# A change to a kernel

A Trainium2 kernel in raw Bass. Each change is traced through the code before it is run; then its result is given, and at the end why.

## The inputs

From the reference program:

~~~python
D_MODEL = 1024
BATCH = 1
SEQ = 512
DEPTH = 2
DEC_BATCH = 1
DEC_SEQ = 32
PAST_LEN = 256
CHUNK = 64
HEAD_DIM = 64
N_HEADS_A = 8
N_HEADS_B = 8
WIDTH_A = N_HEADS_A * HEAD_DIM
WIDTH_B = N_HEADS_B * HEAD_DIM
MIX_WIDTH = WIDTH_A + WIDTH_B
IDX_HEADS = 8
IDX_DIM = 64
TOPK_MAX = 256
Q_BLOCK = 128
N_BUCKETS = 32
T5_MAX_DISTANCE = 128
D_FF = 2816
CONV_WIDTH = 3
EPS = 1e-6
PROJ_SPLITS = (WIDTH_A, WIDTH_A, WIDTH_A, WIDTH_B, WIDTH_B, WIDTH_B, IDX_HEADS * IDX_DIM, IDX_DIM, IDX_HEADS)
PROJ_WIDTH = 3 * WIDTH_A + 3 * WIDTH_B + IDX_HEADS * IDX_DIM + IDX_DIM + IDX_HEADS
kernel_name = "hybrid_stickbreaking_dsa_convffn_step"
_drawn_inputs = setup_inputs
def setup_inputs(seed: int = 0) -> dict:
    key = jax.random.key(seed)
    ks = jax.random.split(key, 20)
    f32 = jnp.float32
    nrm = lambda k, shape, s=1.0: jax.random.normal(k, shape, f32) * s
    return {
        "x_prompt": nrm(ks[0], (BATCH, SEQ, D_MODEL)),
        "x_sample": nrm(ks[1], (DEC_BATCH, DEC_SEQ, D_MODEL)),
        "cache_a_k": nrm(ks[2], (DEPTH, DEC_BATCH, PAST_LEN, N_HEADS_A, HEAD_DIM)),
        "cache_a_v": nrm(ks[3], (DEPTH, DEC_BATCH, PAST_LEN, N_HEADS_A, HEAD_DIM)),
        "cache_b_k": nrm(ks[4], (DEPTH, DEC_BATCH, PAST_LEN, N_HEADS_B, HEAD_DIM)),
        "cache_b_v": nrm(ks[5], (DEPTH, DEC_BATCH, PAST_LEN, N_HEADS_B, HEAD_DIM)),
        "cache_idx_k": nrm(ks[6], (DEPTH, DEC_BATCH, PAST_LEN, IDX_DIM)),
        "state_ffn_conv": nrm(ks[7], (DEPTH, DEC_BATCH, CONV_WIDTH - 1, 2 * D_FF)),
        "rel_bias": nrm(ks[8], (N_BUCKETS, N_HEADS_B), 0.5),
        "norm1": 1.0 + nrm(ks[9], (DEPTH, D_MODEL), 0.01),
        "w_in": nrm(ks[10], (DEPTH, D_MODEL, PROJ_WIDTH), D_MODEL ** -0.5),
        "q_norm": 1.0 + nrm(ks[11], (DEPTH, HEAD_DIM), 0.01),
        "k_norm": 1.0 + nrm(ks[12], (DEPTH, HEAD_DIM), 0.01),
        "w_out": nrm(ks[13], (DEPTH, MIX_WIDTH, D_MODEL), MIX_WIDTH ** -0.5),
        "norm2": 1.0 + nrm(ks[14], (DEPTH, D_MODEL), 0.01),
        "w_up": nrm(ks[15], (DEPTH, D_MODEL, 2 * D_FF), D_MODEL ** -0.5),
        "conv_w": nrm(ks[16], (DEPTH, CONV_WIDTH, 2 * D_FF), CONV_WIDTH ** -0.5),
        "conv_b": nrm(ks[17], (DEPTH, 2 * D_FF), 0.01),
        "w_down": nrm(ks[18], (DEPTH, D_FF, D_MODEL), D_FF ** -0.5),
    }
def setup_inputs(seed=0):
    import zlib
    import numpy as np
    out = dict(_drawn_inputs(seed))
    spreads = {}
    factors = {'q_norm': 8.0, 'k_norm': 6.074, 'norm2': 3.924, 'conv_b': 4.445}
    for name, (base, spread) in spreads.items():
        noise = np.random.default_rng([zlib.crc32(name.encode()), seed]).standard_normal(out[name].shape)
        drawn = base * np.exp(spread * noise) if base else spread * noise
        out[name] = __import__('jax').numpy.asarray(drawn.astype(out[name].dtype))
    for name, factor in factors.items():
        out[name] = (out[name] * factor).astype(out[name].dtype)
    return out
~~~

## The kernel

This version passes the check below. Parts that the changes do not touch are left out, as marked.

~~~python
from contextlib import ExitStack
import math
import numpy as np
import concourse.bass as bass
from concourse import mybir
F32 = mybir.dt.float32
F32R = mybir.dt.float32r
BF16 = mybir.dt.bfloat16
ALU = mybir.AluOpType
ACT = mybir.ActivationFunctionType
P = 128
DM, SEQ, DEPTH, DEC, PAST = 1024, 512, 2, 32, 256
CHUNK, HD, NH, IDX_HEADS = 64, 64, 8, 8
DFF = 2816
EPS = 1e-6
N_BUCKETS, T5_MAX = 32, 128
TOK = SEQ + DEC
HALF = TOK // 2
KT = DM // P
PAIRS = NH // 2
QB = SEQ // P
KS = PAST + DEC
SKB = 3
TOPK_P = min(256, SEQ // 4)
TOPK_S = min(256, (PAST + DEC) // 4)
FT = DFF // P
PARTS = [8, 8, FT - 16]
UFT = 2 * FT
BIG = float(2.0 ** 100)
OUTSIDE = -3.0e38
TAKEN = -3.35e38
TAKEN_MAX = -3.2e38
EARLY = 3
AHEAD = KT - 2
X_CHUNKS = 4
LINE = 640
REL0 = 511
ZCAP = 40.0
COLS = [SEQ - c * P for c in range(QB)]
WOFF = [sum((b + 1) * P for b in range(c)) for c in range(QB + 1)]
def t5_bucket_of(rel):
    half, exact = N_BUCKETS // 2, N_BUCKETS // 4
    base = half if rel > 0 else 0
    n = abs(rel)
    if n < exact:
        return base + n
    large = exact + int(np.float32(np.log(np.float32(n / exact)) / np.float32(math.log(T5_MAX / exact)))
                        * np.float32(half - exact))
    return base + min(large, half - 1)
def constants():
    k, q = np.arange(P)[:, None], np.arange(P)[None, :]
    ident = (k == q)
    f = np.stack([ident, np.ones((P, P)), (k // HD == q // HD), (k + q == P - 1)]).astype(np.float32)
    neg = np.stack([-(k >= q).astype(np.float32), -np.ones((P, P))]).astype(np.float32)
    rep = (k % DEC == q % DEC) & (k < DEC)
    b = np.stack([ident, np.where(k >= q, -BIG, 0.0), rep]).astype(np.float32)
    hot = np.zeros((N_BUCKETS, LINE), np.float32)
    for r in range(LINE):
        hot[t5_bucket_of(r - REL0), r] = 1.0
    return f, neg, b, hot
class Events:
    def __init__(self, sem, keys, by=1):
        self.sem = sem
        self.nth = {k: (i + 1) * by for i, k in enumerate(keys)}
        assert len(self.nth) == len(keys) and keys
        self.per_layer = len(keys) * by
    def at(self, layer, key, this_layer=True):
        return layer * self.per_layer + (self.per_layer * this_layer + self.nth[key])
    def last(self, layer, key):
        return layer * self.per_layer + self.nth[key]
def product(kind, i):
    return [("G", kind, i, 0), ("G", kind, i, 1)]
B_TILES = [(h, b) for h in range(NH) for b in range(QB)] + [("s", 0), ("s", 1)]
# ... lines 74 to 77 left out
    def take():
        half = halves.pop(0)
        if half[3] == 1:
            leave.append(("E", *half[1:3]))
        return [half]
    def left():
        unit = leave.pop(0)
        if unit[1] in ("ak", "bv"):
            turn.append(("T", *unit[1:]))
        return [unit]
    def turned():
        return [turn.pop(0)] if turn else []
# ... lines 90 to 146 left out
def schedule():
# ... lines 148 to 175 left out
        last = part == len(PARTS) - 1
# ... lines 177 to 192 left out
    for st in s:
# ... lines 194 to 202 left out
    return units, out
def ring_before(i, n, slots, total=None):
    if i >= slots:
        return True, i - slots
    return False, max(j for j in range(n) if j % slots == i % slots)
def trunk(nc, io, out):
    units, steps = schedule()
    NU = len(units)
    unit_no = {u: n for n, u in enumerate(units)}
    RAW, SPLIT = 2, 2
# ... lines 213 to 221 left out
    with ctx:
        def sb(name, shape, dt=F32):
            return ctx.enter_context(nc.sbuf_tensor(name, shape, dt))
        def sem(name):
            return ctx.enter_context(nc.semaphore(name))
# ... lines 227 to 229 left out
        with ExitStack() as early:
            def eb(name, shape, dt=F32):
                return early.enter_context(nc.sbuf_tensor(name, shape, dt))
# ... lines 233 to 235 left out
        with ExitStack() as pro:
            x_nat = pro.enter_context(nc.sbuf_tensor("x_nat", [P, QB, DM], F32))
            xs_nat = pro.enter_context(nc.sbuf_tensor("xs_nat", [DEC, DM], F32))
# ... lines 239 to 258 left out
        ident, ones, head_ones, anti = (cf[:, i, :] for i in range(4))
# ... lines 260 to 262 left out
        with ExitStack() as same:
            work = same.enter_context(nc.sbuf_tensor("work", [P, WOFF[QB]], F32))
        sp_lo = sb("sp_lo", [P, WOFF[QB]], F32R)
        wts = sb("wts", [P, WOFF[QB]])
        prob = sb("prob", [P, 2, SEQ])
# ... lines 268 to 270 left out
        sq = sb("sq", [P, 2, TOK])
        nraw = sb("nraw", [P, TOK])
        rows = sb("rows", [P, QB, P])
        rows_s = sb("rows_s", [DEC, P])
        iw_nat = sb("iw_nat", [P, QB + 1, IDX_HEADS])
        gains = sb("gains", [P, 2, KT])
        qk_gain = sb("qk_gain", [P, 2])
        par = sb("par", [P, 6, UFT])
        top8 = sb("top8", [P, QB - 1, 8])
        stat = sb("stat", [P, 4, 4])
        tails = sb("tails", [P, 4, UFT])
        par_nat = cache[0:UFT].rearrange("p a b -> p (a b)")[:, 0:6 * P].rearrange("p (a c) -> p a c", a=6)
        tail_nat = rows[0:UFT]
        one_c = sb("one_c", [P, 1])
        cr_f32 = wts[:, LINE:LINE + 2 * P].rearrange("p (a c) -> p a c", a=2)
        cb_f32 = work[:, LINE:LINE + 3 * P].rearrange("p (a c) -> p a c", a=3)
        U = TOK + 4
        ubuf = {"ua": work[:, 0:U], "ug": work[:, U:2 * U]}
        u_both = work[:, 0:2 * U].rearrange("p (k u) -> p k u", k=2)
        state_in = par[:, 4:6, :].rearrange("p s (k f) -> p f k s", k=2)
        tail_at = [tails[:, 2 * g:2 * g + 2, :].rearrange("p s (k f) -> p f k s", k=2) for g in range(2)]
        cbuf = {"ua": wts[:, 0:U - 2], "ug": wts[:, U:2 * U - 2]}
        g_ps = [ctx.enter_context(nc.psum_tensor(f"g_ps{i}", [P, 2, 512], F32)) for i in range(2)]
        a_pair = [ctx.enter_context(nc.psum_tensor(f"a_ps{i}", [P, 2, 512], F32)) for i in range(2)]
        a_ps = [a_pair[i // 2][:, i % 2, :] for i in range(4)]
        slots = g_ps + a_pair
        def gslot(key):
            return slots[slot_of[key]]
        line_dram = nc.dram_tensor("bias_line", (NH, LINE), F32, kind="Internal").ap()
        def ev(name, keys, by=1):
            return Events(sem(name), keys, by)
        loaded = [ev(f"loaded{i}", [n for n in range(NU) if n % RAW == i], 16) for i in range(RAW)]
        hi_done = ev("hi_done", list(range(NU)))
        lo_done = ev("lo_done", list(range(NU)))
        g_full = ev("g_full", ends)
        g_free = [ev(f"g_free{i}", slot_uses[i]) for i in range(4)]
        par_in = ev("par_in", ["p"], 16 * 5)
        gains_in = ev("gains_in", ["g"], 32)
        cache_in = {k: ev("cache_in_" + k, ["k"], 32 if k == "i" else 16) for k in "abi"}
        vcache_in = {k: ev("vcache_in_" + k, ["v"], 16) for k in "ab"}
        x_keys = [st for st in steps if st[0] == "X"]
        x_split = ev("x_split", x_keys)
        x_new = ev("x_new", [("wo", m) for m in range(KT)] + [("wd", m) for m in range(3 * KT)])
# ... lines 314 to 316 left out
        sqx_done = ev("sqx_done", [("R", 1), ("R", 2)])
        r_full = ev("r_full", [st for st in steps if st[0] == "R"])
        v_done = ev("v_done", norms)
        y_done = ev("y_done", norms)
        r_done = ev("r_done", norms)
        e_done = ev("e_done", [st for st in steps if st[0] == "E"])
# ... lines 323 to 326 left out
        kc_done = ev("kc_done", ["i", "a", "b"])
        IB = QB + 1
        itiles = [(p, e, b) for p in range(PAIRS) for e in range(2) for b in range(1, IB)]
        def score_of(b):
            if b == QB:
                return score[0:DEC, WOFF[QB] - P:]
            return score[:, WOFF[b] - P:WOFF[b + 1] - P]
        i_full = ev("i_full", itiles)
        i_relu = ev("i_relu", itiles)
        i_add = ev("i_add", itiles)
        tk_done = ev("tk_done", ["p", "s"])
        heads = list(range(NH))
        az_full = ev("az_full", heads + ["s"])
        a_min = ev("a_min", [(h, j) for h in heads for j in (1, 2, 0)] + [("s", 0), ("s", 1)])
        a_ln = ev("a_ln", [(h, j) for h in heads for j in (1, 2, 0)] + [("s", 0), ("s", 1)])
        z_keys = [(h, j) for h in heads for j in (1, 2, 0)]
        s_hi = ev("s_hi", z_keys)
        s_lo = ev("s_lo", [(h, j) for h in heads for j in (1, 2)])
        s_lo0 = ev("s_lo0", heads)
        a_sp = ev("a_sp", [(h, j) for h in heads for j in (1, 2, 0)] + [("s", 0), ("s", 1)])
        as_full = ev("as_full", heads + ["s"])
        a_w = ev("a_w", heads + ["s"])
        o_full = ev("o_full", [("a", h) for h in heads] + [("a", "s")] + [("b", h) for h in heads] + [("b", "s")])
        o_out = ev("o_out", [("a", h) for h in heads] + [("a", "s")] + [("b", h) for h in heads] + [("b", "s")])
        btiles = B_TILES
        bl_full = ev("bl_full", btiles)
        b_max = ev("b_max", btiles)
        b_exp = ev("b_exp", btiles)
        b_rcp = ev("b_rcp", btiles)
        b_nrm = ev("b_nrm", btiles)
        bt_full = ev("bt_full", btiles)
        bt_out = ev("bt_out", btiles)
        o_hi = ev("o_hi", list(range(KT)))
        o_split = ev("o_split", list(range(KT)))
        c_tap = ev("c_tap", [(n, f) for f in range(FT) for n in ("ua", "ug")])
        c_done = ev("c_done", [(n, f) for f in range(FT) for n in ("ua", "ug")])
        silu = ev("silu", list(range(FT)))
        a_prod = ev("a_prod", list(range(FT)))
        a_hi = ev("a_hi", list(range(FT)))
        a_lo = ev("a_lo", list(range(FT)))
        tail_nat_done = ev("tail_nat_done", ["t"])
        tail_out = ev("tail_out", ["t"], 64)
        spacer = sem("spacer")
        pro_in = sem("pro_in")
        pro_x = [sem(f"pro_x{i}") for i in range(X_CHUNKS)]
        pro_bias = sem("pro_bias")
        pro_line = sem("pro_line")
        pro_set = sem("pro_set")
        pro_turn = sem("pro_turn")
        pro_turned = sem("pro_turned")
        bias_tiles = [(strip[:, h, :], SEQ) for h in range(NH)] + [(bias_s[:, g, :], KS) for g in range(2)]
# ... lines 378 to 382 left out
        def gview(key, parts=P):
            return gslot(key)[0:parts, :, 0:HALF]
        def halves(ap):
            return ap.rearrange("p (a b) -> p a b", a=2)
        def unit_shape(n):
            kind, i = units[n]
            if kind == "ik":
                return KT, HD + IDX_HEADS
            if kind == "wd":
                return PARTS[i // KT], P
            return KT, P
        def unit_source(l, n):
# ... lines 395 to 405 left out
            else:
                W = NH * HD
# ... lines 408 to 413 left out
        def q_slot(kind, p):
            return q_use.index((kind, p)) % 2
        def k_slot(kind, p):
            return k_use.index((kind, p)) % 2
        def rows_source(kind, p):
            if (kind, p) == ("bv", PAIRS - 1):
                return prob_f(0)
            if kind in ("av", "bv"):
                return (nraw, vb)[p % 2][:]
            return k_t[:, k_slot(kind, p), :]
        def z_view(c):
            bank, off = [(0, 0), (1, 0), (2, 0), (1, COLS[1])][c]
            return a_ps[bank][:, off:off + COLS[c]]
        def w_view(t, c):
            off = [0, 512, 1024, 512 + COLS[1]][c]
            return t[:, off:off + COLS[c]]
        ZB = [(0, 512), (512, 512), (1024, 256)]
        SPLIT_W = [512, COLS[1], 256]
        sp_hi = act_hi[:, PAIRS:KT, :].rearrange("p a b -> p (a b)")
        def prob_f(j):
            return prob[:].rearrange("p a b -> p (a b)")[:, 0:TOK] if j % 2 == 0 else nraw[:]
        sq_keys = list(sq_done.nth)
        def sq_slot(key):
            return sq[:, sq_keys.index(key) % 2, :]
        def turn_ps(i):
            return (a_ps[2], a_ps[3], g_ps[0][:, 0, :], g_ps[1][:, 0, :])[i % 4]
        def x_high(act, which, j):
            act.activation(prob_f(j), x_t[:, j, :], ACT.Copy, scale=gains[:, which - 1, j:j + 1])
            act.drain()
            act.activation(h_hi[:, j, :], prob_f(j), ACT.Copy).then_inc(xg_done.sem, 1)
        def x_low(pool, j):
            pool.tensor_tensor(h_lo[:, j, :], prob_f(j), h_hi[:, j, :].bitcast(F32), ALU.subtract).then_inc(x_split.sem, 1)
        def squares(dve, j):
            part, total = sq[:, 0, :], sq[:, 1, :]
            if j == 0:
                dve.tensor_tensor(total, x_t[:, 0, :], x_t[:, 0, :], ALU.mult)
            else:
                dve.tensor_tensor(part, x_t[:, j, :], x_t[:, j, :], ALU.mult)
                dve.drain()
                dve.tensor_tensor(total, total, part, ALU.add)
            dve.drain()
            if j == KT - 1:
                dve.sem_inc(sqx_done.sem, 1)
        def x_low(pool, j):
            pool.tensor_tensor(h_lo[:, j, :], prob_f(j), h_hi[:, j, :].bitcast(F32), ALU.subtract).then_inc(x_split.sem, 1)
        def freed(eng, key):
            eng.sem_inc(g_free[slot_of[key]].sem, 1)
        row_keys = list(rows_out.nth)
        def prev_rows(eng, l, kind, p):
            i = row_keys.index((kind, p) if kind != "ik" else ("ik",))
            if i:
                eng.wait_ge(rows_out.sem, rows_out.at(l, row_keys[i - 1]))
            else:
                eng.wait_ge(tail_out.sem, tail_out.last(l, "t"))
        def idx_shape(b):
            return (b * P, (b + 1) * P, P) if b < QB else (SEQ, KS, DEC)
        def b_width(t):
            return KS if t[0] == "s" else (t[1] + 1) * P
        o_keys = list(o_full.nth)
        def o_high(j):
            return act_lo[:, (j + KT // 2) % KT, :]
        def f_place(f):
            part = 0
            while f >= PARTS[part]:
                f -= PARTS[part]
                part += 1
            return part, f
        def v_product(pe, l, w, h):
            p = h // 2
            if h == 0:
                pe.wait_ge(t_done.sem, t_done.at(l, ("T", w + "v", PAIRS - 1)))
            key = o_keys[o_keys.index((w, h)) - 1]
            if o_keys.index((w, h)):
                pe.wait_ge(o_out.sem, o_out.at(l, key))
            for c in range(QB):
                mm = pe.matmul(a_ps[3][:, c * P:SEQ], v_nat[:, c, p * P:(p + 1) * P], w_view(wts, c), start=(c == 0), stop=(c == QB - 1), skip_group_check=True)
            mm.then_inc(o_full.sem, 1)
        def user_done(eng, l, kind, p, now=True):
            def w(e, key):
                eng.wait_ge(e.sem, e.at(l, key, now))
# ... lines 494 to 505 left out
        def q_free(eng, l, kind, p):
            same, m = ring_before(q_use.index((kind, p)), len(q_use), 2)
            user_done(eng, l, *q_use[m], now=same)
        def k_free(eng, l, kind, p):
            same, m = ring_before(k_use.index((kind, p)), len(k_use), 2)
            user_done(eng, l, *k_use[m], now=same)
        def topk_rounds(dve, l):
            prompt = [(P, score_of(b), excl[:, WOFF[b]:WOFF[b + 1]]) for b in range(1, QB)]
            sample = [(DEC, score_of(QB), excl_s[:])]
            dve.wait_ge(bl_full.sem, bl_full.last(l, ("s", 1)))
            for b in range(1, QB):
                dve.memset(score_of(b)[0:CHUNK, b * P + CHUNK:(b + 1) * P], OUTSIDE)
# ... lines 518 to 533 left out
        def o_evac(dve, l, w, h):
            dve.wait_ge(o_full.sem, o_full.at(l, (w, h)))
            if (w, h) == ("a", 0):
                dve.wait_ge(g_full.sem, g_full.last(l, ("G", "wd", 3 * KT - 1)))
            t0 = 0 if w == "a" else PAIRS
            if h == "s":
                for e in range(2):
                    r = slice(e * HD, (e + 1) * HD)
                    src = a_ps[3][r, 0:PAIRS * 64].rearrange("p (t e q) -> p t e q", t=PAIRS, e=2)[:, :, e, :]
                    dve.tensor_copy(o_t[r, t0:t0 + PAIRS, SEQ:TOK], src)
            else:
                r = slice((h % 2) * HD, (h % 2 + 1) * HD)
                dve.tensor_copy(o_t[r, t0 + h // 2, 0:SEQ], a_ps[3][r, :])
            dve.drain()
            dve.sem_inc(o_out.sem, 1)
        block = ctx.enter_context(nc.Block())
        @block.sync
        def _(sp):
# ... lines 552 to 574 left out
            with sp.Fori(0, DEPTH) as l:
                for st in steps:
                    k = st[0]
                    if k == "L":
                        n = st[1]
                        same, m = ring_before(n, NU, RAW)
                        sp.wait_ge(lo_done.sem, lo_done.at(l, m, same))
                        sp.sem_inc(spacer, 1)
                        kt, c = unit_shape(n)
                        sp.dma_start(raw[:, n % RAW, 0:kt, 0:c], unit_source(l, n)).then_inc(loaded[n % RAW].sem, 16)
                    elif k == "LG":
                        sp.wait_ge(xg_done.sem, xg_done.at(l, ("X", 1, KT - 1)))
                        sp.sem_inc(spacer, 1)
                        sp.wait_ge(r_done.sem, r_done.last(l, ("bk", PAIRS - 1)))
                        sp.sem_inc(spacer, 1)
                        sp.dma_start(gains[:], io["gains"][l]).then_inc(gains_in.sem, 16)
                        sp.dma_start(qk_gain[:], io["qk_gain"][l]).then_inc(gains_in.sem, 16)
                    elif k == "LK":
                        w = st[1]
                        if w == "i":
                            sp.wait_ge(g_full.sem, g_full.last(l, ("par",)))
                            sp.sem_inc(spacer, 1)
                            src = io["cache_idx_k"][l][0].rearrange("(t p) d -> p t d", p=P)
# ... lines 598 to 851 left out
        def _(pe):
# ... lines 853 to 857 left out
            for j in range(KT):
# ... lines 859 to 863 left out
                for t in range(QB):
                    pe.transpose(g[:, 0, t * P:(t + 1) * P], x_nat[:, t, j * P:(j + 1) * P], ident)
                pe.transpose(g[:, 1, 0:DEC], xs_nat[:, j * P:(j + 1) * P], ident[0:DEC, 0:DEC]).then_inc(pro_full, 1)
            pe.wait_ge(pro_free, KT)
            pe.wait_ge(pro_line, 16 * (2 * NH + 1))
            for i, (b, w) in enumerate(bias_tiles):
                if i >= 4:
                    pe.wait_ge(pro_turned, i - 3)
                pe.matmul(turn_ps(i)[:, 0:w], anti, b, start=True, stop=True).then_inc(pro_turn, 1)
            pe.wait_ge(pro_turned, len(bias_tiles))
            for s in (i_full, az_full, as_full, o_full, bl_full, bt_full, r_full):
                pe.sem_inc(s.sem, s.per_layer)
            with pe.Fori(0, DEPTH) as l:
                for st in steps:
                    k = st[0]
                    if st[:3] in use_no:
                        g = gslot(st[:3])
                        if not (k == "G" and st[3] == 1):
# ... lines 882 to 884 left out
                            if slot == 2 and turn == 0:
                                pe.wait_ge(v_done.sem, v_done.at(l, ("R", 2)))
                            elif slot == 3 and turn == 0:
                                pe.wait_ge(o_out.sem, o_out.at(l, ("b", "s")))
                                pe.wait_ge(bt_out.sem, bt_out.at(l, ("s", 1)))
                            else:
                                pe.wait_ge(g_free[slot].sem, g_free[slot].at(l, mine[turn - 1], turn > 0))
                    if k == "G":
                        n = unit_no[(st[1], st[2])]
# ... lines 894 to 896 left out
                        if st[3] == 0:
                            pe.wait_ge(lo_done.sem, lo_done.at(l, n))
                        for j in range(st[3] * kt // 2, (st[3] + 1) * kt // 2):
                            xh, xl = h_hi[:, j, :], h_lo[:, j, :]
# ... lines 901 to 904 left out
                            if kind == "wd":
                                xh, xl = act_hi[:, j, :], act_lo[:, j, :]
                                if i % KT == 0:
                                    pe.wait_ge(a_lo.sem, a_lo.at(l, sum(PARTS[:i // KT]) + j))
                            if kind == "wo":
                                xh, xl = o_high(j), act_hi[:, j, :]
                                if i < 2:
                                    pe.wait_ge(o_split.sem, o_split.at(l, j))
                            for a in range(2):
                                mov = slice(a * HALF, (a + 1) * HALF)
# ... lines 915 to 938 left out
                    elif k == "R":
                        if st[1] == 1:
                            pe.wait_ge(g_free[2].sem, g_free[2].last(l, slot_uses[2][-1]))
                            pe.wait_ge(sqx_done.sem, sqx_done.at(l, st))
                        else:
                            pe.wait_ge(b_exp.sem, b_exp.at(l, btiles[-1]))
                            pe.wait_ge(sqx_done.sem, sqx_done.at(l, st))
                        for a in range(2):
                            mm = pe.matmul(a_ps[a][:, 0:HALF], ones, sq[:, 1, a * HALF:(a + 1) * HALF], start=True, stop=True)
# ... lines 948 to 954 left out
                    elif k == "T":
                        kind, p = st[1], st[2]
                        if kind == "bk":
                            pe.wait_ge(r_done.sem, r_done.at(l, ("bk", p)))
                            pe.sem_inc(spacer, 1)
                        else:
                            pe.wait_ge(e_done.sem, e_done.at(l, ("E", kind, p)))
                            pe.sem_inc(spacer, 1)
                        c = HD + IDX_HEADS if kind == "ik" else P
                        src = rows_source(kind, p)[0:c]
                        for t in range(QB):
                            pe.transpose(g[:, 0, t * P:t * P + c], src[:, t * P:(t + 1) * P], ident[0:c, 0:c])
                        pe.transpose(g[0:DEC, 1, 0:c], src[:, SEQ:TOK], ident[0:c, 0:c]).then_inc(g_full.sem, 1)
                    elif k == "tail":
                        pe.wait_ge(a_hi.sem, a_hi.at(l, FT - 1))
# ... lines 970 to 973 left out
                    elif k == "IDX":
                        p = st[1]
                        pe.wait_ge(e_done.sem, e_done.at(l, ("E", "iq", p)))
                        if p == 0:
                            pe.wait_ge(ikdup.sem, l * ikdup.per_layer + 2 * ikdup.per_layer)
                            pe.wait_ge(kc_done.sem, kc_done.at(l, "i"))
                            pe.wait_ge(o_out.sem, o_out.last(l, ("b", "s")))
                            pe.wait_ge(v_done.sem, v_done.at(l, ("R", 1)))
                            pe.wait_ge(g_free[3].sem, g_free[3].last(l, slot_uses[3][-1]))
                        for e in range(2):
                            for b in range(1, IB):
# ... lines 985 to 989 left out
                                keys = ik_t[:, 0:w] if b < QB else iks_t[:, 0:w]
                                pe.matmul(a_ps[i % 4][0:nq, 0:w], q_pad[:, q_slot("iq", p), e, q0:q0 + nq], keys, start=True, stop=True).then_inc(i_full.sem, 1)
                    elif k == "AZ":
                        h = st[1]
                        p, e = divmod(h, 2)
                        pe.wait_ge(e_done.sem, e_done.at(l, ("E", "ak", p)))
                        if h == 0:
                            pe.wait_ge(i_relu.sem, i_relu.at(l, itiles[-1]))
# ... lines 998 to 1005 left out
                    elif k == "AS":
                        h = st[1]
                        pe.wait_ge(a_sp.sem, a_sp.at(l, (h, 1)))
                        last = w_view(work, QB - 1)
                        pe.matmul(z_view(3), neg_tri, last, start=False, stop=False, skip_group_check=True)
                        for c in (2, 1, 0):
                            if c == 2:
                                pe.wait_ge(s_lo.sem, s_lo.at(l, (h, 2)))
                            if c == 0:
                                pe.wait_ge(s_lo0.sem, s_lo0.at(l, h))
                            z = z_view(c)
                            pe.matmul(z[:, (3 - c) * P:], neg_ones, last, start=False, stop=False, skip_group_check=True)
# ... lines 1018 to 1026 left out
                    elif k in ("ASZ", "ASS", "ASV"):
                        zs = [a_ps[0][:, 0:256], a_ps[0][:, 256:512], a_ps[1][0:DEC, 0:256]]
                        if k == "ASZ":
                            pe.wait_ge(a_w.sem, a_w.at(l, NH - 1))
                            pe.wait_ge(kc_done.sem, kc_done.at(l, "a"))
                            pe.wait_ge(vcache_in["a"].sem, vcache_in["a"].at(l, "v"))
                            for kb in range(SKB):
# ... lines 1034 to 1040 left out
                        elif k == "ASS":
                            pe.wait_ge(a_sp.sem, a_sp.at(l, ("s", 1)))
                            sps = [work[:, 0:256], work[:, 256:512], work[0:DEC, 512:768]]
                            pe.matmul(zs[0], neg_tri, sps[0], start=False, stop=False, skip_group_check=True)
# ... lines 1045 to 1047 left out
                            pe.matmul(zs[1], neg_ones[0:DEC, :], sps[2], start=False, stop=True, skip_group_check=True)
                            pe.matmul(zs[2], neg_tri[0:DEC, 0:DEC], sps[2], start=False, stop=True, skip_group_check=True).then_inc(as_full.sem, 1)
                        else:
                            pe.wait_ge(a_w.sem, a_w.at(l, "s"))
                            pe.wait_ge(o_out.sem, o_out.at(l, ("a", NH - 1)))
                            for p in range(PAIRS):
                                for kb in range(SKB):
# ... lines 1055 to 1058 left out
                    elif k == "BL" and st[1] < len(btiles):
# ... lines 1060 to 1065 left out
                            pe.wait_ge(a_w.sem, a_w.at(l, "s"))
                        if i >= 2:
                            pe.wait_ge(b_exp.sem, b_exp.at(l, btiles[i - 2]))
                        if t == (0, 1):
                            pe.wait_ge(tk_done.sem, tk_done.at(l, "p"))
                        if h == "s":
                            if b == 0:
                                pe.wait_ge(kc_done.sem, kc_done.at(l, "b"))
                                pe.wait_ge(tk_done.sem, tk_done.at(l, "s"))
                            for r in range(2):
                                p = 2 * b + r
                                pe.matmul(z[r * 64:(r + 1) * 64, :], q_smp[:, p, :, :], ks_t["b"][:, p, :], start=True, stop=False, skip_group_check=True)
                            pe.matmul(z, rep_b[0:DEC, :], excl_s[:], start=False, stop=True, skip_group_check=True).then_inc(bl_full.sem, 1)
                        else:
                            p, e = divmod(h, 2)
                            if b == 0 and e == 0:
                                pe.wait_ge(r_done.sem, r_done.at(l, ("bk", p)))
                            pe.matmul(z, q_pad[:, q_slot("bq", p), e, b * P:(b + 1) * P], k_t[:, k_slot("bk", p), 0:w], start=True, stop=False)
                            pe.matmul(z, ident_b, excl[:, WOFF[b]:WOFF[b] + w], start=False, stop=True).then_inc(bl_full.sem, 1)
                    elif k == "BT":
                        i = st[1]
                        pe.wait_ge(b_nrm.sem, b_nrm.at(l, btiles[i]))
                        if i:
                            pe.wait_ge(bt_out.sem, bt_out.at(l, btiles[i - 1]))
                        w = b_width(btiles[i])
                        for c in range((w + P - 1) // P):
                            n = min(P, w - c * P)
                            mm = pe.transpose(a_ps[2][0:n, c * P:(c + 1) * P], prob[:, i % 2, c * P:c * P + n], ident)
                        mm.then_inc(bt_full.sem, 1)
                    elif k == "BV":
                        if st[1] != "s":
                            pe.wait_ge(bt_out.sem, bt_out.at(l, (st[1], QB - 1)))
                            v_product(pe, l, "b", st[1])
                        else:
                            pe.wait_ge(bt_out.sem, bt_out.at(l, ("s", 1)))
                            pe.wait_ge(vcache_in["b"].sem, vcache_in["b"].at(l, "v"))
                            pe.wait_ge(o_out.sem, o_out.at(l, ("b", NH - 1)))
                            for p in range(PAIRS):
                                for kb in range(SKB):
                                    r = P if kb < 2 else DEC
                                    o = (p // 2) * 384 + kb * P + (p % 2) * 64
                                    mm = pe.matmul(a_ps[3][:, p * 64:(p + 1) * 64], vs_nat["b"][0:r, kb, p * P:(p + 1) * P], wts[0:r, o:o + 64],
                                                   start=(kb == 0), stop=(kb == SKB - 1))
                            mm.then_inc(o_full.sem, 1)
            for i in range(QB + 1):
                if i == 0:
                    pe.wait_ge(x_new.sem, (DEPTH + 1) * x_new.per_layer)
                    pe.wait_ge(tail_nat_done.sem, (DEPTH + 1) * tail_nat_done.per_layer)
                if i >= 2:
# ... lines 1115 to 1120 left out
        def _(dve):
# ... lines 1122 to 1125 left out
            dve.memset(q_smp[:], 0.0)
            dve.memset(one_c[:], 1.0)
            dve.memset(excl[:, 0:P], 0.0)
            dve.drain()
            dve.memset(excl[0:CHUNK, CHUNK:P], -BIG)
            dve.drain()
            dve.sem_inc(pro_set, 1)
            for j in range(KT):
                dve.wait_ge(pro_full, j + 2)
                g = g_ps[(j + 1) % 2]
                dve.tensor_copy(x_t[:, j, 0:SEQ], g[:, 0, :])
                dve.tensor_copy(x_t[:, j, SEQ:TOK], g[:, 1, 0:DEC])
                dve.drain()
                dve.sem_inc(pro_free, 1)
                if j < EARLY:
                    squares(dve, j)
            dve.sem_inc(x_new.sem, x_new.per_layer)
            for i, (b, w) in enumerate(bias_tiles):
                dve.wait_ge(pro_turn, i + 1)
                dve.tensor_copy(b, turn_ps(i)[:, 0:w]).then_inc(pro_turned, 1)
            dve.drain()
            for s in g_free + [v_done, r_done, e_done, kc_done, i_add, tk_done, a_min, a_sp, s_lo0, o_out, b_max, b_rcp, o_split, sqx_done, c_done, a_prod, a_lo]:
                dve.sem_inc(s.sem, s.per_layer)
            for j in range(EARLY, AHEAD):
                squares(dve, j)
            with dve.Fori(0, DEPTH) as l:
                topk = topk_rounds(dve, l)
                for st in steps:
                    k = st[0]
                    if k == "par":
                        dve.wait_ge(g_full.sem, g_full.at(l, st))
                        dve.wait_ge(gains_in.sem, gains_in.at(l, "g"))
                        dve.tensor_copy(par[:].rearrange("p a f -> p (a f)"), gslot(st)[:, 0, 0:6 * UFT])
                        dve.tensor_scalar(qk_gain[:, 0:1], qk_gain[:, 0:1], HD ** -0.5, None, ALU.mult)
                        dve.drain()
                        freed(dve, st)
                    elif k == "kc":
                        dve.wait_ge(g_full.sem, g_full.at(l, st))
                        dve.wait_ge(o_full.sem, o_full.last(l, (st[1], "s")))
                        g = gslot(st)
                        for a in range(2):
                            dve.tensor_copy(ks_t[st[1]][:, 2 * a:2 * a + 2, 0:PAST], g[:, a, :].rearrange("p (b k) -> p b k", b=2))
                        dve.drain()
                        dve.sem_inc(kc_done.sem, 1)
                        freed(dve, st)
                    elif k == "kci":
                        dve.wait_ge(g_full.sem, g_full.at(l, st))
                        dve.wait_ge(i_full.sem, i_full.last(l, itiles[-1]))
                        dve.tensor_copy(iks_t[:, 0:PAST], gslot(st)[:, 0, 0:PAST])
                        dve.drain()
# ... lines 1176 to 1229 left out
                    elif k == "E":
# ... lines 1231 to 1233 left out
                        if kind in ("iq", "aq"):
# ... lines 1235 to 1238 left out
                            if kind == "aq":
                                dve.drain()
                                if p == 0:
                                    dve.wait_ge(o_full.sem, o_full.last(l, ("b", "s")))
                                for e in range(2):
                                    r = slice(e * HD, (e + 1) * HD)
                                    dve.tensor_copy(q_smp[r, p, e, :], q_pad[r, q_slot(kind, p), e, SEQ:TOK])
                        elif kind in ("ik", "av", "bv", "ak"):
# ... lines 1247 to 1258 left out
                            if kind == "ik":
                                dve.wait_ge(i_full.sem, i_full.last(l, itiles[-1]))
                                dve.tensor_copy(ik_t[0:HD, :], dst[0:HD, :])
                                dve.tensor_copy(iks_t[0:HD, PAST:KS], dst[0:HD, SEQ:TOK])
# ... lines 1263 to 1273 left out
                        else:
                            col = p if kind == "ua" else FT + p
                            u = ubuf[kind]
                            if p == 0:
                                dve.wait_ge(r_done.sem, r_done.at(l, ("R", 2)))
                                dve.wait_ge(bt_out.sem, bt_out.at(l, ("s", 1)))
                                dve.memset(u[:, 0:2], 0.0)
# ... lines 1281 to 1309 left out
                    elif k == "IDX":
                        for e in range(2):
                            for b in range(1, IB):
# ... lines 1313 to 1317 left out
                                if h == 0 and b == 1:
                                    dve.wait_ge(t_done.sem, t_done.at(l, ("T", "ik", 0)))
                                    dve.wait_ge(g_full.sem, g_full.last(l, ("G", "wd", 3 * KT - 1)))
                                dst = score_of(b)
                                if h == 0:
# ... lines 1323 to 1331 left out
                    elif k == "AZ":
# ... lines 1333 to 1336 left out
                        else:
                            dve.wait_ge(c_done.sem, c_done.last(l, ("ug", FT - 1)))
                        for j in (1, 2, 0):
                            o, w = ZB[j]
                            dve.tensor_scalar(work[:, o:o + w], a_ps[j][:, 0:w], ZCAP, None, ALU.min).then_inc(a_min.sem, 1)
                    elif k == "AP":
                        h = st[1]
                        for j in (1, 2, 0):
                            o, w = ZB[j]
                            dve.wait_ge(a_ln.sem, a_ln.at(l, (h, j)))
                            dve.tensor_tensor(work[:, o:o + w], work[:, o:o + w], a_ps[j][:, 0:w], ALU.max).then_inc(a_sp.sem, 1)
                        dve.wait_ge(s_hi.sem, s_hi.at(l, (h, 0)))
                        dve.tensor_tensor(sp_lo[:, 0:SPLIT_W[0]], work[:, 0:SPLIT_W[0]], sp_hi[:, 0:SPLIT_W[0]].bitcast(F32), ALU.subtract).then_inc(s_lo0.sem, 1)
                    elif k == "ASZ":
                        dve.wait_ge(az_full.sem, az_full.at(l, "s"))
                        dve.wait_ge(as_full.sem, as_full.at(l, NH - 1))
                        views = ((P, 0, 512, a_ps[0]), (DEC, 512, 256, a_ps[1]))
                        for j, (r, o, w, z) in enumerate(views):
                            dve.tensor_scalar(work[0:r, o:o + w], z[0:r, 0:w], ZCAP, None, ALU.min).then_inc(a_min.sem, 1)
                    elif k == "ASP":
                        views = ((P, 0, 512, a_ps[0]), (DEC, 512, 256, a_ps[1]))
                        for j, (r, o, w, z) in enumerate(views):
                            dve.wait_ge(a_ln.sem, a_ln.at(l, ("s", j)))
                            dve.tensor_tensor(work[0:r, o:o + w], work[0:r, o:o + w], z[0:r, 0:w], ALU.max).then_inc(a_sp.sem, 1)
                    elif k == "ASV":
                        o_evac(dve, l, "a", "s")
                    elif k == "AW":
                        o_evac(dve, l, "a", st[1])
                    elif k == "BL":
                        i = st[1]
                        if i < len(btiles):
                            t = btiles[i]
                            w = b_width(t)
                            dve.wait_ge(bl_full.sem, bl_full.at(l, t))
                            if i >= 4:
                                dve.wait_ge(b_nrm.sem, b_nrm.at(l, btiles[i - 4]))
                                dve.sem_inc(spacer, 1)
                            else:
                                dve.wait_ge(b_nrm.sem, b_nrm.last(l, btiles[i - 4]))
                                dve.sem_inc(spacer, 1)
                            bias = bias_s[:, t[1], :] if t[0] == "s" else strip[:, t[0], SEQ - w:SEQ]
                            dve.tensor_tensor_reduce(a_ps[i % 2][:, 0:w], a_ps[i % 2][:, 0:w], bias, 1.0, TAKEN, ALU.add, ALU.max, stat[:, i % 4, 0:1])
                            dve.drain()
                            dve.tensor_scalar(stat[:, i % 4, 1:2], stat[:, i % 4, 0:1], -1.0, None, ALU.mult).then_inc(b_max.sem, 1)
                        if i:
                            dve.wait_ge(b_exp.sem, b_exp.at(l, btiles[i - 1]))
                            s = (i - 1) % 4
                            dve.reciprocal(stat[:, s, 3:4], stat[:, s, 2:3]).then_inc(b_rcp.sem, 1)
                    elif k == "BV":
                        o_evac(dve, l, "b", st[1])
                    elif k == "O":
                        j = st[1]
                        dve.wait_ge(o_hi.sem, o_hi.at(l, j))
                        dve.tensor_tensor(act_hi[:, j, :], o_t[:, j, :], o_high(j).bitcast(F32), ALU.subtract).then_inc(o_split.sem, 1)
            for i in range(QB + 1):
                r = P if i < QB else DEC
                dve.wait_ge(y_full, i + 1)
                dst = x_nat[:, i, :] if i < QB else xs_nat[:]
                dve.tensor_copy(dst.rearrange("p (a c) -> p a c", a=2), g_ps[i % 2][0:r, :, :]).then_inc(y_nat, 1)
        @block.gpsimd
        def _(pool):
            for s in (lo_done, s_lo, b_nrm):
                pool.sem_inc(s.sem, s.per_layer)
            pool.sem_inc(x_split.sem, x_split.per_layer - AHEAD)
            for j in range(AHEAD):
                pool.wait_ge(xg_done.sem, xg_done.at(-1, ("X", 1, j)))
                x_low(pool, j)
            with pool.Fori(0, DEPTH) as l:
                for st in steps:
                    k = st[0]
                    if k == "C":
                        n = st[1]
                        kt, c = unit_shape(n)
                        pool.wait_ge(hi_done.sem, hi_done.at(l, n))
                        s = n % SPLIT
                        pool.tensor_tensor(w_lo[:, s, 0:kt, 0:c], raw[:, n % RAW, 0:kt, 0:c], w_hi[:, s, 0:kt, 0:c].bitcast(F32), ALU.subtract).then_inc(lo_done.sem, 1)
                    elif k == "X":
                        pool.wait_ge(xg_done.sem, xg_done.at(l, st))
                        x_low(pool, st[2])
                    elif k == "AP":
                        h = st[1]
                        for j in (1, 2):
                            o, w = ZB[j][0], SPLIT_W[j]
                            pool.wait_ge(s_hi.sem, s_hi.at(l, (h, j)))
                            pool.tensor_tensor(sp_lo[:, o:o + w], work[:, o:o + w], sp_hi[:, o:o + w].bitcast(F32), ALU.subtract).then_inc(s_lo.sem, 1)
                    elif k == "BL" and st[1]:
                        i = st[1] - 1
                        w = b_width(btiles[i])
                        pool.wait_ge(b_rcp.sem, b_rcp.at(l, btiles[i]))
                        pool.sem_inc(spacer, 1)
                        pool.tensor_scalar(prob[:, i % 2, 0:w], prob[:, i % 2, 0:w], stat[:, i % 4, 3:4], 1.0, ALU.mult, ALU.mult).then_inc(b_nrm.sem, 1)
_OUT = [("y_p", (1, SEQ, DM)), ("y_s", (1, DEC, DM)),
        ("p_ak", (DEPTH, 1, SEQ, NH, HD)), ("p_av", (DEPTH, 1, SEQ, NH, HD)),
        ("p_bk", (DEPTH, 1, SEQ, NH, HD)), ("p_bv", (DEPTH, 1, SEQ, NH, HD)),
        ("p_ik", (DEPTH, 1, SEQ, HD)), ("p_conv", (DEPTH, 1, 2, 2 * DFF)),
        ("s_ak", (DEPTH, 1, DEC, NH, HD)), ("s_av", (DEPTH, 1, DEC, NH, HD)),
        ("s_bk", (DEPTH, 1, DEC, NH, HD)), ("s_bv", (DEPTH, 1, DEC, NH, HD)),
        ("s_ik", (DEPTH, 1, DEC, HD)), ("s_conv", (DEPTH, 1, 2, 2 * DFF))]
def kernel(**inputs):
    import concourse.bacc as bacc
    from concourse.bass_utils import run_bass_kernel_spmd
    nc = bacc.Bacc("TRN2", target_bir_lowering=False, num_devices=1)
    data = {k: np.ascontiguousarray(v) for k, v in inputs.items()}
    norm1, norm2 = (data.pop(n).reshape(DEPTH, KT, P).transpose(0, 2, 1) for n in ("norm1", "norm2"))
    data["gain_0"] = np.ascontiguousarray(norm1[0])
    data["gains"] = np.ascontiguousarray(np.stack([np.roll(norm1, -1, axis=0), norm2], 2))
    qk = np.stack([data.pop("q_norm"), data.pop("k_norm")], 2)
    data["qk_gain"] = np.ascontiguousarray(np.concatenate([qk, qk], 1))
    data["c_f32"], data["c_neg"], data["c_mask"], data["hot"] = constants()
    io = {}
    arrays = {}
    for name, a in data.items():
        arrays["in_" + name] = a
        io[name] = nc.dram_tensor("in_" + name, a.shape, mybir.dt.from_np(a.dtype), kind="ExternalInput").ap()
    out = {}
    for name, shape in _OUT:
        ap = nc.dram_tensor("out_" + name, shape, F32, kind="ExternalOutput").ap()
# ... lines 1454 to 1464 left out
~~~

## The check

Each version is built for the chip and then run in the instruction-level simulator with its race detector on. The run must end, and the outputs must be finite and agree with the reference within bounds. A version can fail by a data race, a semaphore race, a deadlock, NaN or inf, wrong values, a read of memory that it has not written, or a refusal by the build. The simulator fills memory that was never written with NaN and refuses most reads of bytes that still belong to an earlier tile. The race detector takes semaphore waits and drains, with what follows from them, as order. Queue order serves between TensorE's matmuls and transposes, except in the row-tile case below; on another engine it does not order a compute instruction's write after an earlier compute instruction's read, whatever the distance. It also counts as data races, when nothing orders them, two engines on one PSUM bank and 32-partition quadrant, reads included; two matmuls from different row tiles of one tiling mode into one bank and quadrant; and two Pool instructions in which different Q7 cores both read or both write the same 16 partitions, the cores being counted from each operand's start partition. A wait on an engine's compute instruction covers its earlier compute instructions. Most reads of SBUF or PSUM bytes last written under another tensor's name are refused, padding included.

## Change 1, to the kernel above

~~~diff
--- before.py
+++ after.py
@@ -289,6 +289,7 @@
         u_both = work[:, 0:2 * U].rearrange("p (k u) -> p k u", k=2)
         state_in = par[:, 4:6, :].rearrange("p s (k f) -> p f k s", k=2)
         tail_at = [tails[:, 2 * g:2 * g + 2, :].rearrange("p s (k f) -> p f k s", k=2) for g in range(2)]
+        diag = work[:, 0:2 * P].rearrange("p (a c) -> p a c", a=2)
         cbuf = {"ua": wts[:, 0:U - 2], "ug": wts[:, U:2 * U - 2]}
         g_ps = [ctx.enter_context(nc.psum_tensor(f"g_ps{i}", [P, 2, 512], F32)) for i in range(2)]
         a_pair = [ctx.enter_context(nc.psum_tensor(f"a_ps{i}", [P, 2, 512], F32)) for i in range(2)]
@@ -352,8 +353,7 @@
         bl_full = ev("bl_full", btiles)
         b_max = ev("b_max", btiles)
         b_exp = ev("b_exp", btiles)
-        b_rcp = ev("b_rcp", btiles)
-        b_nrm = ev("b_nrm", btiles)
+        b_diag = ev("b_diag", btiles)
         bt_full = ev("bt_full", btiles)
         bt_out = ev("bt_out", btiles)
         o_hi = ev("o_hi", list(range(KT)))
@@ -1084,13 +1084,13 @@
                             pe.matmul(z, ident_b, excl[:, WOFF[b]:WOFF[b] + w], start=False, stop=True).then_inc(bl_full.sem, 1)
                     elif k == "BT":
                         i = st[1]
-                        pe.wait_ge(b_nrm.sem, b_nrm.at(l, btiles[i]))
+                        pe.wait_ge(b_diag.sem, b_diag.at(l, btiles[i]))
                         if i:
                             pe.wait_ge(bt_out.sem, bt_out.at(l, btiles[i - 1]))
                         w = b_width(btiles[i])
                         for c in range((w + P - 1) // P):
                             n = min(P, w - c * P)
-                            mm = pe.transpose(a_ps[2][0:n, c * P:(c + 1) * P], prob[:, i % 2, c * P:c * P + n], ident)
+                            mm = pe.matmul(a_ps[2][0:n, c * P:(c + 1) * P], prob[:, i % 2, c * P:c * P + n], diag[:, i % 2, :], start=True, stop=True)
                         mm.then_inc(bt_full.sem, 1)
                     elif k == "BV":
                         if st[1] != "s":
@@ -1144,7 +1144,7 @@
                 dve.wait_ge(pro_turn, i + 1)
                 dve.tensor_copy(b, turn_ps(i)[:, 0:w]).then_inc(pro_turned, 1)
             dve.drain()
-            for s in g_free + [v_done, r_done, e_done, kc_done, i_add, tk_done, a_min, a_sp, s_lo0, o_out, b_max, b_rcp, o_split, sqx_done, c_done, a_prod, a_lo]:
+            for s in g_free + [v_done, r_done, e_done, kc_done, i_add, tk_done, a_min, a_sp, s_lo0, o_out, b_max, b_diag, o_split, sqx_done, c_done, a_prod, a_lo]:
                 dve.sem_inc(s.sem, s.per_layer)
             for j in range(EARLY, AHEAD):
                 squares(dve, j)
@@ -1368,12 +1368,7 @@
                             t = btiles[i]
                             w = b_width(t)
                             dve.wait_ge(bl_full.sem, bl_full.at(l, t))
-                            if i >= 4:
-                                dve.wait_ge(b_nrm.sem, b_nrm.at(l, btiles[i - 4]))
-                                dve.sem_inc(spacer, 1)
-                            else:
-                                dve.wait_ge(b_nrm.sem, b_nrm.last(l, btiles[i - 4]))
-                                dve.sem_inc(spacer, 1)
+                            dve.sem_inc(spacer, 1)
                             bias = bias_s[:, t[1], :] if t[0] == "s" else strip[:, t[0], SEQ - w:SEQ]
                             dve.tensor_tensor_reduce(a_ps[i % 2][:, 0:w], a_ps[i % 2][:, 0:w], bias, 1.0, TAKEN, ALU.add, ALU.max, stat[:, i % 4, 0:1])
                             dve.drain()
@@ -1381,7 +1376,9 @@
                         if i:
                             dve.wait_ge(b_exp.sem, b_exp.at(l, btiles[i - 1]))
                             s = (i - 1) % 4
-                            dve.reciprocal(stat[:, s, 3:4], stat[:, s, 2:3]).then_inc(b_rcp.sem, 1)
+                            dve.reciprocal(stat[:, s, 3:4], stat[:, s, 2:3])
+                            dve.drain()
+                            dve.tensor_scalar(diag[:, (i - 1) % 2, :], ident, stat[:, s, 3:4], None, ALU.mult).then_inc(b_diag.sem, 1)
                     elif k == "BV":
                         o_evac(dve, l, "b", st[1])
                     elif k == "O":
@@ -1395,7 +1392,7 @@
                 dve.tensor_copy(dst.rearrange("p (a c) -> p a c", a=2), g_ps[i % 2][0:r, :, :]).then_inc(y_nat, 1)
         @block.gpsimd
         def _(pool):
-            for s in (lo_done, s_lo, b_nrm):
+            for s in (lo_done, s_lo):
                 pool.sem_inc(s.sem, s.per_layer)
             pool.sem_inc(x_split.sem, x_split.per_layer - AHEAD)
             for j in range(AHEAD):
@@ -1419,12 +1416,6 @@
                             o, w = ZB[j][0], SPLIT_W[j]
                             pool.wait_ge(s_hi.sem, s_hi.at(l, (h, j)))
                             pool.tensor_tensor(sp_lo[:, o:o + w], work[:, o:o + w], sp_hi[:, o:o + w].bitcast(F32), ALU.subtract).then_inc(s_lo.sem, 1)
-                    elif k == "BL" and st[1]:
-                        i = st[1] - 1
-                        w = b_width(btiles[i])
-                        pool.wait_ge(b_rcp.sem, b_rcp.at(l, btiles[i]))
-                        pool.sem_inc(spacer, 1)
-                        pool.tensor_scalar(prob[:, i % 2, 0:w], prob[:, i % 2, 0:w], stat[:, i % 4, 3:4], 1.0, ALU.mult, ALU.mult).then_inc(b_nrm.sem, 1)
 _OUT = [("y_p", (1, SEQ, DM)), ("y_s", (1, DEC, DM)),
         ("p_ak", (DEPTH, 1, SEQ, NH, HD)), ("p_av", (DEPTH, 1, SEQ, NH, HD)),
         ("p_bk", (DEPTH, 1, SEQ, NH, HD)), ("p_bv", (DEPTH, 1, SEQ, NH, HD)),
~~~

### Trace

1. The diff, hunk by hunk.
 - New view `diag` = `work[:, 0:256]` as two [128, 128] slots, with no new allocation.
 - `b_rcp` and `b_nrm` give way to `b_diag`, 34 keys.
 - PE "BT" waits on `b_diag`. Its transpose becomes a matmul of `prob` (stationary) with `diag[:, i % 2, :]` into `a_ps[2]`.
 - DVE's initial increments name `b_diag`.
 - DVE "BL" loses the wait on `b_nrm`(i-4) and keeps one spacer increment.
 - DVE after `b_exp`: reciprocal, drain, then `tensor_scalar` of `ident` by `stat[:, s, 3:4]` into `diag`, incrementing `b_diag`.
 - Pool loses `b_nrm`'s initial increment and its whole BL block, the wait on `b_rcp` included.

2. Arithmetic. A matmul gives `lhsT.T @ rhs`. Here lhsT is prob [query, key] and rhs is diagonal with 1/sum of each query row, so out[key, query] = prob[query, key] / sum[query]. That equals the transpose of the normalised tile. Tile (0,0) has w=128 and one block; tile (0,3) has w=512 and four blocks, filling 2 KiB, one bank. The sample tiles have w=288: blocks of 128, 128 and 32, the last onto `a_ps[2][0:32, 256:384]`. Contraction is over 128 rows in every case, and sample z has all 128 rows filled by `r * 64` blocks. Could a zero of `diag` meet a NaN? Softmax numerators after subtraction of the row maximum are at most 1, and columns stop at w, so only this tile's exponentials are read. The values agree up to fp32 rounding.

3. Legality. `prob`, `work` and the output are fp32. All blocks start at row 0 and use the same 128 rows, so no second row tile appears. Each matmul has `start=True`, which clears bits for the bank but not data; no block accumulates, so earlier blocks survive. The DVE operation reads SBUF `ident` and a [P,1] fp32 scalar and writes SBUF. DVE reads `ident` after `pro_full`, posted by PE transposes that used it.

4. Semaphore counts. `b_diag.at(0, tile 0)` = 34+1 = 35; DVE adds 34 after the drain and 1 per tile. Tile 16 in layer 0 needs 51; tile 33 needs 68; tile 0 in layer 1 needs 69. DVE's BL steps i=1..34 handle tiles 0..33, so counts match. All increments come from DVE in its own order. The removed names do not remain in the printed initial lists.

5. Does PE see finished `prob`? It formerly waited for Pool's scaling. Now `b_diag`(i) follows DVE's `wait_ge(b_exp...)` for tile i, so ACT's exponential is complete. Pool no longer touches `prob` here, so no writer is left uncovered.

6. Can `diag` be overwritten while PE reads it? Tile 2 writes slot 0, last read by BT of tile 0. DVE first waits for `b_exp`(2). That ACT instruction wrote `prob[:, 0]`, which BT of tile 0 also reads, so it needs ordering after BT 0. ACT's lines are left out. However, the printed waits of DVE, PE and Pool before tile 2's exponential give nothing that forces BT 0 finished: `b_max`(2) waits on `bl_full`(2), issued beside BT. Since this version passed with two prob slots, ACT must hold that wait itself, most naturally through its evacuation posting `bt_out`.
 Could the order have come through the removed waits? `b_nrm`(i-4) is Pool's scaling before BT, not after it, and reaches back four tiles. It could not order BT(i-2). So `b_exp`(2) carries BT 0, and likewise tile 33 against 31.

7. The `stat` slots without `b_nrm`(i-4). Take i=4, slot 0.
 - Column 0: written by the reduce, read by tile 0's negation on DVE; drains in steps 1 to 3 stand between.
 - Column 1: read by ACT at tile 0; DVE waited for `b_exp`(0) in step 1.
 - Column 2: ACT writes after `b_max`(4), which covers DVE's reciprocal of tile 0.
 - Column 3: the reader is now DVE's `tensor_scalar` of tile 0, and later drains separate it from tile 4's reciprocal.
 In layer 1, tile 0 reuses slot 0 of tile 32; many drains follow that read.
 The Trainium skill says a same-engine read-after-write is not safe without synchronisation; the new `dve.drain()` stands between the reciprocal and its scalar's use. The final step i=34 has this drain too, without a reduce.

8. Are these bytes of `work` free? `work` sits in the `same` stack and `sp_lo` is allocated after it closes, so the two plausibly share bytes. Question: does a read of `diag` meet bytes last written as `sp_lo`? DVE writes each slot whole under `work` before PE's first read, which waits for `b_diag`.
 Prior readers of columns 0..255: PE's ASS reads `work` and AS reads the split parts. DVE's `bl_full` wait on a later PE matmul covers both. ACT's Ln and `s_hi` precede `b_exp`(0). Pool's `s_lo` slices start at 512 and 1024, outside `diag`. Head 0..7 AS products are likewise earlier on PE.

9. Later users. `ubuf["ua"]` begins at column 0. Its first DVE write waits for `bt_out` ("s",1), which follows `bt_full` of tile 33, the last diag reader. In the next layer AZ waits for `c_done` and rewrites `work` through `a_min`; no reader takes an old diag value. Whether topk_rounds or b_phase places another use of `work` within this phase is left out. Its printed rounds touch `score`, `excl` and `excl_s`, and DVE topk could not keep state in `work` while the A heads rewrite it.

10. Transitive orders lost with Pool's block. Pool "C" has `hi_done`, "X" has `xg_done`, and "AP" has `s_hi`; each carries its own order. DVE's loss of `b_nrm`: Pool reads of `prob` in X reach DVE through `x_split`, PE and `g_full`; Pool reads of `sp_hi` reach it through `s_lo` and PE. These routes do not use `b_nrm`.

11. PSUM banks and deadlock. BT still writes only `a_ps[2]`, after `bt_out`(i-1). The new DVE work touches no PSUM. The dependency bl → max → exp → diag → BT replaces one with a longer Pool leg, and DVE's diag sits at the same step as the old reciprocal. No cycle is added.

12. Weighing. The riskiest new access is DVE's overwrite of a diag slot while PE may read it; `dve.wait_ge(b_exp.sem, b_exp.at(l, btiles[i - 1]))` closes it, through the prob slot of the same parity. The reuse of `work` is closed by `bl_full` before and `bt_out` ("s",1) after. The remaining risk is an unseen user of `work`. The forecast is a pass.

Verdict before the run: it passes the check (chance of passing: 87 in 100).

### Result

The version passed the check. It also gave the right result on a Trainium2 chip.

## Why change 1 passed

A near version deadlocked:

~~~text
DeadlockException: Deadlock detected!
simulate(): machine quiescent with 13 timeline(s) still parked — deadlock:
  Core 0: PE waits for DVE, DVE waits for PE.
  The program has branches, so an instruction said to be still to come may never run.
  Core 0: PE is stuck at I-6047 (Matmult, kernel.py:1093): b_diag (Sem149) is 2 and must be >= 35. DVE I-12033 (TensorScalarPtr, kernel.py:1380) adds 1 on each pass of its loop, and DVE is stuck in that loop at I-12067; 33 more instructions would add to it.
[cut]
~~~

From that version to this one:

~~~diff
--- before.py
+++ after.py
@@ -1145,5 +1145,5 @@
                 dve.tensor_copy(b, turn_ps(i)[:, 0:w]).then_inc(pro_turned, 1)
             dve.drain()
-            for s in g_free + [v_done, r_done, e_done, kc_done, i_add, tk_done, a_min, a_sp, s_lo0, o_out, b_max, o_split, sqx_done, c_done, a_prod, a_lo]:
+            for s in g_free + [v_done, r_done, e_done, kc_done, i_add, tk_done, a_min, a_sp, s_lo0, o_out, b_max, b_diag, o_split, sqx_done, c_done, a_prod, a_lo]:
                 dve.sem_inc(s.sem, s.per_layer)
             for j in range(EARLY, AHEAD):
@@ -1369,4 +1369,5 @@
                             w = b_width(t)
                             dve.wait_ge(bl_full.sem, bl_full.at(l, t))
+                            dve.sem_inc(spacer, 1)
                             bias = bias_s[:, t[1], :] if t[0] == "s" else strip[:, t[0], SEQ - w:SEQ]
                             dve.tensor_tensor_reduce(a_ps[i % 2][:, 0:w], a_ps[i % 2][:, 0:w], bias, 1.0, TAKEN, ALU.add, ALU.max, stat[:, i % 4, 0:1])
~~~

The count of `b_diag` is where this could most easily have broken. `Events.at` adds a whole layer's count: `layer * self.per_layer + (self.per_layer * this_layer + self.nth[key])`. With 34 tiles, PE's first wait, `pe.wait_ge(b_diag.sem, b_diag.at(l, btiles[i]))`, asks for 34 + 1 = 35. Layer 0's 34 tiles alone cannot supply that. DVE's initial list, which now names `b_diag`, adds the 34 first.

The near version left the name out of that list. Its message says `b_diag` is 2 and must be >= 35: PE stands at the first BT matmul. DVE had posted tiles 0 and 1 and then waited for PE, likely at `bl_full` for tile 3, since the message does not name that wait.

The other risk is overwriting a `diag` slot that PE still reads. `dve.wait_ge(b_exp.sem, b_exp.at(l, btiles[i - 1]))` bears on it, because that exponential refills the `prob` slot of the same parity, which the same BT reads. ACT's lines are left out; the detector found no race. The new `dve.drain()` orders the reciprocal before its use as a scalar. The count rule comes from the code and the message.

The trace in hindsight. The forecast was right. Step 4 decided it: it found 35 for the first wait, 34 of them from DVE's initial increment, the figure in the near version's message. Recounted, 51, 68 and 69 also hold. Step 6 rested on left-out ACT lines and argued partly from the earlier version having passed; the race-free run settles that some order exists, but not that ACT waits on `bt_out`. The doubt in steps 9 and 12 about an unseen user of `work` is settled for the simulator by the clean run, and the chip's result was right as well.

To carry over. When a handoff gets a new semaphore whose wait targets include a whole layer's offset, check that the producing engine's initial increment names it, and compute the first wait's value against what can have been posted by then.
